# A change to a kernel

A Trainium2 kernel in raw Bass. Each change is traced through the code before it is run; then its result is given, and at the end why.

## The inputs

From the reference program:

~~~python
D_MODEL = 1024
BATCH = 1
SEQ = 1024
DEPTH = 1
DEC_BATCH = 1
DEC_SEQ = 32
PAST_LEN = 512
CHUNK = 64
N_META = 16
D_RG = 1024
N_RG_HEADS = 16
RG_HEAD_DIM = D_RG // N_RG_HEADS
RG_CONV = 4
RG_C = 8.0
D_CV = 1024
CV_CONV = 31
D_MIX = D_RG + D_CV
D_IN = 2 * D_RG + 3 * D_CV
EPS = 1e-6
kernel_name = 'hymba_rglru_conformer_stream_step'
_drawn_inputs = setup_inputs
def setup_inputs(seed: int = 0) -> dict:
    key = jax.random.key(seed)
    ks = jax.random.split(key, 24)
    f32 = jnp.float32
    nrm = lambda k, s, sc: jax.random.normal(k, s, f32) * sc
    u = jax.random.uniform(ks[12], (DEPTH, D_RG), f32, 0.9, 0.999)
    a0 = u ** (1.0 / RG_C)
    lam = jnp.log(a0) - jnp.log1p(-a0)
    return {
        'x_prompt': nrm(ks[0], (BATCH, SEQ, D_MODEL), 1.0),
        'x_sample': nrm(ks[1], (DEC_BATCH, DEC_SEQ, D_MODEL), 1.0),
        'state_rg_h': nrm(ks[2], (DEPTH, DEC_BATCH, D_RG), 0.5),
        'state_rg_conv': nrm(ks[3], (DEPTH, DEC_BATCH, RG_CONV - 1, D_RG), 1.0),
        'state_cv_conv': nrm(ks[4], (DEPTH, DEC_BATCH, CV_CONV - 1, D_CV), 0.5),
        'meta_tokens': nrm(ks[5], (N_META, D_MODEL), 1.0),
        'pre_norm_g': 1.0 + nrm(ks[6], (DEPTH, D_MODEL), 0.02),
        'w_in': nrm(ks[7], (DEPTH, D_MODEL, D_IN), D_MODEL ** -0.5),
        'rg_conv_w': nrm(ks[8], (DEPTH, RG_CONV, D_RG), RG_CONV ** -0.5),
        'rg_conv_b': nrm(ks[9], (DEPTH, D_RG), 0.02),
        'rg_wa': nrm(ks[10], (DEPTH, N_RG_HEADS, RG_HEAD_DIM, RG_HEAD_DIM), RG_HEAD_DIM ** -0.5),
        'rg_ba': nrm(ks[11], (DEPTH, D_RG), 0.02),
        'rg_wx': nrm(ks[13], (DEPTH, N_RG_HEADS, RG_HEAD_DIM, RG_HEAD_DIM), RG_HEAD_DIM ** -0.5),
        'rg_bx': nrm(ks[14], (DEPTH, D_RG), 0.02),
        'rg_lambda': lam,
        'cv_conv_w': nrm(ks[15], (DEPTH, CV_CONV, D_CV), CV_CONV ** -0.5),
        'cv_conv_b': nrm(ks[16], (DEPTH, D_CV), 0.02),
        'cv_ln_g': 1.0 + nrm(ks[17], (DEPTH, D_CV), 0.02),
        'cv_ln_b': nrm(ks[18], (DEPTH, D_CV), 0.02),
        'cv_w_pw2': nrm(ks[19], (DEPTH, D_CV, D_CV), D_CV ** -0.5),
        'cv_b_pw2': nrm(ks[20], (DEPTH, D_CV), 0.02),
        'w_out': nrm(ks[21], (DEPTH, D_MIX, D_MODEL), D_MIX ** -0.5),
        'post_norm_g': 1.0 + nrm(ks[22], (DEPTH, D_MODEL), 0.02),
    }
def setup_inputs(seed=0):
    import zlib
    import numpy as np
    out = dict(_drawn_inputs(seed))
    spreads = {}
    factors = {'rg_ba': 8.0,
     'rg_bx': 8.0,
     'cv_conv_b': 2.737,
     'cv_ln_g': 4.788,
     'cv_ln_b': 5.623,
     'cv_b_pw2': 3.459,
     'post_norm_g': 3.99}
    for name, (base, spread) in spreads.items():
        noise = np.random.default_rng([zlib.crc32(name.encode()), seed]).standard_normal(out[name].shape)
        drawn = base * np.exp(spread * noise) if base else spread * noise
        out[name] = __import__('jax').numpy.asarray(drawn.astype(out[name].dtype))
    for name, factor in factors.items():
        out[name] = (out[name] * factor).astype(out[name].dtype)
    return out
~~~

## The kernel

This version passes the check below. Parts that the changes do not touch are left out, as marked.

~~~python
from contextlib import ExitStack
import numpy as np
import concourse.bass as bass
from concourse import mybir
from concourse.alu_op_type import AluOpType as ALU
F32 = mybir.dt.float32
F32R = mybir.dt.float32r
ACT = mybir.ActivationFunctionType
P = 128
D = 1024
KT = D // P
META, SEQ, DEC = 16, 1024, 32
T = META + SEQ + DEC
TO = SEQ + DEC
EPS = 1e-6
XCH = [(0, 358), (358, 358), (716, 356)]
OCH = 352
assert sum(n for _, n in XCH) == T and 3 * OCH == TO
# ... lines 19 to 22 left out
R_CH = R_LEN // 3
# ... lines 24 to 26 left out
CW = 31
CPAD = CW - 1
V_SAMPLE_IN = CPAD + META + SEQ + CPAD
V_IN = V_SAMPLE_IN + DEC
C_LEN = SEQ + CPAD + DEC
C_SAMPLE = SEQ + CPAD
C_CH = C_LEN // 3
assert 3 * C_CH == C_LEN and META + C_LEN + CPAD == V_IN
P_CW, P_RW, P_RB, P_BA, P_BX, P_LAM, P_CB, P_LG, P_LB, P_B2, P_PG, P_H0, P_RS, P_CS = (
    0, 31, 35, 36, 37, 38, 39, 40, 41, 42, 43, 44, 45, 48)
PAR = P_CS + CPAD
Q_CW, Q_BA, Q_BX, Q_SP, Q_NSP = PAR, PAR + CW, PAR + CW + 1, PAR + CW + 2, PAR + CW + 3
PARQ = Q_NSP + 1
O_HP, O_HS, O_RP, O_RS, O_CP, O_CS = 0, 1, 2, 5, 8, 38
NOUT = O_CS + CPAD
SECTIONS = ["g", "v", "x", "gc", "gr"]
COLUMN = {"x": 0, "gr": 1, "v": 2, "g": 3, "gc": 4}
NS = len(SECTIONS)
ORDER = {s: i for i, s in enumerate(SECTIONS)}
WSLOT = {"g": 0, "v": 1, "x": 2, "gc": 0, "gr": 1}
# ... lines 47 to 60 stand in the diff
          cv_ln_g, cv_ln_b, cv_w_pw2, cv_b_pw2, w_out, post_norm_g,
          y_prompt, y_sample, rg_h_p, rg_c_p, cv_c_p, rg_h_s, rg_c_s, cv_c_s):
    top = [(nc.sbuf_base + 31) // 32 * 32]
    def take(nbytes):
        at = top[0]
        top[0] = at + (nbytes + 31) // 32 * 32
        assert top[0] <= nc.sbuf_usable_end, (top[0], nc.sbuf_usable_end)
        return at
    def at(name, shape, dt, offset):
# ... lines 70 to 75 stand in the diff
    conv_out = at("conv_out", [KT, C_LEN], F32, conv_at)
    yc_lo = at("yc_lo", [KT, C_LEN], F32R, conv_at)
    wstage_at = take(2 * 4 * D)
    wstage = at("wstage", [2, KT, P], F32, wstage_at)
    w_hi = new("w_hi", [2, KT, P], F32R)
    w_lo = new("w_lo", [2, KT, P], F32R)
    w2_at = take(2 * 4 * D)
    w2_hi = at("w2_hi", [KT, P], F32R, w2_at)
    w2_lo = at("w2_lo", [KT, P], F32R, w2_at + 4 * D)
    par = new("par", [KT, PARQ])
    ident = new("ident", [P])
    mean_w = new("mean_w", [P])
    eps_col = new("eps_col", [1])
    WHI = [w_hi[:, 0], w_hi[:, 1], w2_hi[:, :, :]]
    WLO = [w_lo[:, 0], w_lo[:, 1], w2_lo[:, :, :]]
    arena = top[0]
    def phase(start):
        spot = [start]
        def put(name, shape, dt=F32):
            o = spot[0]
            spot[0] = (o + 4 * int(np.prod(shape)) + 31) // 32 * 32
            assert spot[0] <= nc.sbuf_usable_end, (name, spot[0], nc.sbuf_usable_end)
            return at(name, shape, dt, o)
        return put, spot
    put, spot = phase(conv_at)
# ... lines 101 to 105 left out
    put, spot = phase(arena)
# ... lines 107 to 131 left out
    par_rows = at("par_rows", [D], F32, arena)
    put2, spot2 = phase(cv_bufs)
    sqs = put2("sqs", [4, C_LEN])
    rstd_at = spot2[0]
    rstd_b = put2("rstd_b", [C_LEN])
    silu_l = at("silu_l", [2, TO], F32, cv_bufs)
    state_rows = at("state_rows", [D], F32, rstd_at)
    assert arena + 4 * KT * TO <= cv_bufs
# ... lines 140 to 150 stand in the diff
    ctx = ExitStack()
    with ctx:
        def sem(name):
            return ctx.enter_context(nc.semaphore(name))
# ... lines 155 to 171 left out
        w_loaded = [sem("w_loaded0"), sem("w_loaded1")]
# ... lines 173 to 175 left out
        late_los = sem("late_los")
        proj = sem("proj")
# ... lines 178 to 183 left out
        gr_read = sem("gr_read")
        gates = sem("gates")
        gates_read = sem("gates_read")
# ... lines 187 to 216 left out
        centred = sem("centred")
        squared = sem("squared")
        sq_used = sem("sq_used")
        sq_paired = sem("sq_paired")
        var_done = sem("var_done")
        ln_rstd = sem("ln_rstd")
# ... lines 223 to 228 stand in the diff
        st_out = sem("st_out")
        silu_loaded = [sem("silu_loaded0"), sem("silu_loaded1")]
        pw = sem("pw")
        yc = sem("yc")
        yr_in = sem("yr_in")
        yh = sem("yh")
        yl = sem("yl")
        oproj = sem("oproj")
# ... lines 237 to 250 stand in the diff
        xp_v = x_prompt.rearrange("b t d -> (b t) d")
        xs_v = x_sample.rearrange("b t d -> (b t) d")
        first = P - META
        x_tiles = [[(0, meta_tokens, 0, META), (META, xp_v, 0, first)]]
        for t in range(1, 8):
            x_tiles.append([(0, xp_v, first + (t - 1) * P, P)])
        x_tiles.append([(0, xp_v, SEQ - META, META), (META, xs_v, 0, DEC)])
        x_rows = [P] * 8 + [META + DEC]
# ... lines 259 to 263 left out
        out_tiles = [[(0, P), (128, P), (256, P)], [(384, P), (512, P), (640, P)],
# ... lines 265 to 271 left out
        def _(sp):
# ... lines 273 to 340 left out
            with sp.Fori(0, 2) as p:
                for h in range(2):
# ... lines 343 to 346 left out
                    sp.wait_ge(late_los, p * 2 + N_PW - N_IN + 3 + h)
# ... lines 348 to 354 left out
            for h in range(2):
                sp.wait_ge(yc, 4 + h + 1)
                sp.dma_start(silu_l[:, h], silu_spill[6 + h]).then_inc(silu_loaded[h], 16)
                sp.wait_ge(late_los, N_PW - N_IN + 7 + h)
                load_w(h, w_out_v[:, (1 - h) * KT:(2 - h) * KT, 0:P])
            with sp.Fori(1, KT) as e:
                for h in range(2):
# ... lines 362 to 381 stand in the diff
            pool.memset(mean_w[:, :], 1.0 / D).then_inc(consts, 1)
            pool.memset(eps_col[:, :], EPS).then_inc(consts, 1)
# ... lines 384 to 386 left out
            pool.affine_select(out=ident[:, :], in_=ident[:, :], compare_op=ALU.not_equal, fill=1.0,
                               base=0, pattern=[[-1, P]], channel_multiplier=1).then_inc(consts, 1)
            for row, src in par_src:
                n = src.shape[0]
                pool.dma_start(par_rows[row:row + n, :], src).then_inc(par_loaded, 16)
# ... lines 392 to 395 left out
            TT = pool.tensor_tensor
            def take_wait():
                pool.sem_inc(pool_steps, 1)
            def w_lo_part(slot, stage, n):
                pool.wait_ge(w_his, n)
                TT(WLO[slot], wstage[:, stage], WHI[slot], ALU.subtract).then_inc(w_los, 1)
# ... lines 402 to 422 left out
            def tile(c, b, fst, second):
                add_one(c + 1)
                w_lo_part(0, 1, c * NS + 6)
                conv_input(c + 1, 1 - b)
                w_lo_part(1, 0, c * NS + 7)
                w_lo_part(2, 0, c * NS + 8)
                rg_low(c)
                if not fst:
                    y_part(c - 1, c)
                w_lo_part(0, 0, c * NS + 9)
                w_lo_part(1, 1, c * NS + 10)
                if not fst:
                    pool.wait_ge(conv_done, c + 1)
                    if second:
                        TT(csum[:, :], conv_out[:, 0, :], conv_out[:, 1, :], ALU.add).then_inc(csummed, 1)
                    else:
                        pool.wait_ge(csummed, c - 1)
                        take_wait()
                        TT(csum[:, :].rearrange("p (a n) -> p a n", a=1), csum[:, :].rearrange("p (a n) -> p a n", a=1),
                           conv_out[:, bass.ds(c, 1), :], ALU.add).then_inc(csummed, 1)
# ... lines 443 to 447 left out
            pool.memset(rg_in[:, R_SAMPLE_IN + DEC:R_IN + 1], 0.0).then_inc(pads, 1)
# ... lines 449 to 451 left out
            w_lo_part(0, 0, 4)
            conv_input(0, 0)
            w_lo_part(1, 1, 5)
# ... lines 455 to 457 left out
            with pool.Fori(1, KT // 2 - 1) as i:
                tile(i * 2 + 1, 1, False, False)
# ... lines 460 to 467 stand in the diff
                   ALU.subtract).then_inc(v_lo[0], 1)
            y_part(KT - 1, KT - 1 + 3)
            pool.wait_ge(st_rows, 2)
            for dst, row, n in ((rg_h_p[0], O_HP, 1), (rg_h_s[0], O_HS, 1), (rg_c_p[0, 0], O_RP, RPAD),
                                (rg_c_s[0, 0], O_RS, RPAD), (cv_c_p[0, 0], O_CP, CPAD),
                                (cv_c_s[0, 0], O_CS, CPAD)):
                pool.dma_start(dst, state_rows[row:row + n, :]).then_inc(st_out, 16)
            pool.wait_ge(st_out, 16 * 6)
        @block.tensor
        def _(pe):
# ... lines 478 to 481 left out
            def chunk(s, j, bank=None):
                bank = (BANK[s] + j) % 8 if bank is None else bank
                c0, n = (META + j * OCH, OCH) if s in ("gr", "gc") else XCH[j]
                w = WSLOT[s]
                for k in range(KT):
                    mm = product(ps[:, bank, 0:n], WHI[w][:, k], WLO[w][:, k],
                                 act_hi[:, k, c0:c0 + n], act_lo[:, k, c0:c0 + n], k == 0, k == KT - 1)
                mm.then_inc(proj, 1)
            def turn_x(t):
                rows = x_rows[t]
# ... lines 492 to 494 left out
                for k in range(KT):
                    mm = pe.transpose(ps[:, X_BANK[t % 3] + k // 4, k % 4 * P:k % 4 * P + rows],
                                      x_norm[0:rows, t % 2, k * P:(k + 1) * P], ident[0:rows, 0:rows])
                mm.then_inc(x_turned, 1)
            def gate_chunk(j, banks=(GATE_R_BANK, GATE_I_BANK)):
                for m, bank in enumerate(banks):
                    mm = product(ps[:, bank, 0:R_CH], gate_h[:, m], gate_l[:, m],
# ... lines 502 to 552 left out
            for k in range(KT):
                mm = pe.transpose(ps[:, 3 + 4 * (k // 4), k % 4 * P:k % 4 * P + PAR],
                                  par_rows[0:PAR, k * P:(k + 1) * P], ident[0:PAR, 0:PAR])
            mm.then_inc(par_turned, 1)
            pe.wait_ge(w_los, 2)
            for j in range(3):
                chunk("v", j)
            pe.wait_ge(par_ready, 1)
            tile(0, True)
            with pe.Fori(1, KT - 1) as c:
# ... lines 563 to 570 stand in the diff
            for j in range(3):
                chunk("gc", j)
            pe.wait_ge(gr_read, c)
            pe.wait_ge(csummed, KT - 1)
            for j in range(3):
                mm = pe.matmul(ps[:, 1 + j, 0:C_CH], mean_w[:, :], csum[:, j * C_CH:(j + 1) * C_CH],
                               start=True, stop=True)
            mm.then_inc(mean_done, 1)
# ... lines 579 to 584 stand in the diff
                    pe.wait_ge(squared, k + 1)
                else:
                    pe.wait_ge(sq_paired, k // 2 - 1)
                for j in range(3):
                    mm = pe.matmul(ps[:, 4 + j, 0:C_CH], mean_w[:, :], sqs[:, k % 4, j * C_CH:(j + 1) * C_CH],
# ... lines 590 to 597 stand in the diff
            pe.wait_ge(gwl, 2 * c + 2)
            gate_chunk(0, (4, 5))
            def pw_pair(p, fst):
# ... lines 601 to 607 stand in the diff
                        pe.wait_ge(yc, p * 2 + h - 1)
                    for k in range(KT):
                        if fst:
                            if k in LO_POOL:
                                pe.wait_ge(v_lo[0], 2 * LO_POOL.index(k) + 2)
                            else:
                                pe.wait_ge(v_lo[1], 2 * LO_DVE.index(k) + 2)
                        for j in range(3):
                            mm = product(ps[:, 4 * h + j, 0:OCH], WHI[h][:, k], WLO[h][:, k],
                                         act_hi[:, k, j * OCH:(j + 1) * OCH],
                                         act_lo[:, k, j * OCH:(j + 1) * OCH], k == 0, k == KT - 1)
                    mm.then_inc(pw, 1)
                    if fst:
                        pe.wait_ge(gr_read, KT - 1 + 3)
                        pe.wait_ge(gates_read, 6 * KT - 4 + 2 * h)
# ... lines 623 to 626 left out
            pe.wait_ge(gates_read, 6 * KT)
# ... lines 628 to 630 left out
            for k in range(KT):
                mm = pe.transpose(ps[0:NOUT, 3 + 4 * (k // 4), k % 4 * P:(k % 4 + 1) * P],
                                  states[:, k, :], ident[:, :])
            mm.then_inc(st_turned, 1)
            halves = [(act_hi, yc_lo), (act_lo, yr_lo)]
            def o_steps(h, k, j, start, stop):
                hi, lo = halves[h]
# ... lines 638 to 643 stand in the diff
                for k in range(KT):
                    pe.wait_ge(yl, h * KT + k + 1)
                    for j in range(3):
                        mm = o_steps(h, k, j, h == 0 and k == 0, h == 1 and k == KT - 1)
                        if h == 1 and k == KT - 1:
# ... lines 649 to 691 stand in the diff
            def take_wait():
                act.sem_inc(act_steps, 1)
            def w_hi_part(slot, stage):
                A(WHI[slot], wstage[:, stage], ACT.Copy).then_inc(w_his, 1)
            act.preload_act_table(ACT.Sqrt)
            act.wait_ge(consts, 6)
            def x_stats(t):
                rows = x_rows[t]
# ... lines 700 to 702 left out
                A(sq_junk[0:rows, :], x_in[0:rows, t % 4, :], ACT.Square,
                  accum_out=sums[0:rows, t:t + 1]).then_inc(x_ss, 1)
                act.wait_ge(x_ss, t + 1)
                A(sums[0:rows, t:t + 1], sums[0:rows, t:t + 1], ACT.Sqrt, scale=1.0 / D,
                  bias=eps_col[0:rows, :]).then_inc(x_rt, 1)
            def x_hi_part(t):
                rows = x_rows[t]
# ... lines 710 to 732 left out
            def gate_tanh(d):
# ... lines 734 to 737 left out
                A(tanh_g[:, 0:716].rearrange("p (j n) -> p j n", j=2), ps[:, 4:6, 0:358], ACT.Tanh,
                  scale=0.5).then_inc(g_read, 1)
# ... lines 740 to 755 left out
            def rg_setup(c, b, fst, reuse):
                if reuse:
                    act.wait_ge(h_done, 2 * c - 2)
                    take_wait()
                A(par_rg[:, b:b + 1, :], par[:, bass.ds(c, 1), :], ACT.Copy).then_inc(par_rg_set, 1)
# ... lines 761 to 763 left out
                for i in range(2):
                    r = slice(64 * i, 64 * i + 64)
                    act.wait_ge(gatew_loaded, 64)
                    A(gate_h[r, :, 64 * i:64 * i + 64], gate_w[r, :, bass.ds(c, 1), :], ACT.Copy)\
# ... lines 768 to 771 left out
                A(rg_in[:, RPAD + META + SEQ:R_SAMPLE_IN], par_rg[:, b, P_RS:P_RS + RPAD], ACT.Copy)\
                    .then_inc(st_read, 1)
            def root(c):
# ... lines 775 to 781 stand in the diff
                A(rg_in[:, RPAD + 716:RPAD + META + SEQ], ps[:, 0, 0:324], ACT.Copy).then_inc(x_read, 1)
                A(rg_in[:, R_SAMPLE_IN:R_SAMPLE_IN + DEC], ps[:, 0, 324:356], ACT.Copy).then_inc(x_read, 1)
# ... lines 784 to 787 left out
                A(rg_x[:, :], rg_in[:, 0:R_LEN], ACT.Identity, scale=par_rg[:, b, P_RW:P_RW + 1],
                  bias=par_rg[:, b, P_RB:P_RB + 1]).then_inc(rtap0, 1)
            def rg_high(c):
                act.wait_ge(rtaps, 3 * c + 3)
                A(rg_xh[:, :], rg_x[:, :], ACT.Copy).then_inc(rgxh, 1)
            def silu_of_gc(c, n, fst):
                act.wait_ge(proj, n + 3)
# ... lines 795 to 798 left out
            def gates_chunk(c, b, j, banks=(GATE_R_BANK, GATE_I_BANK)):
                cols = slice(j * R_CH, (j + 1) * R_CH)
                for m, (bank, dst, bias) in enumerate(zip(banks, (ra, rd), (Q_BA, Q_BX))):
                    act.wait_ge(gates, 6 * c + 2 * j + m + 1)
                    A(dst[:, cols], ps[:, bank, 0:R_CH], ACT.Tanh, scale=0.5,
                      bias=par_rg[:, b, bias:bias + 1]).then_inc(gates_read, 1)
            def decay(c, b, fst):
# ... lines 806 to 809 left out
                A(rb[:, :], ra[:, :], ACT.Tanh, scale=par_rg[:, b, Q_SP:Q_SP + 1],
                  bias=par_rg[:, b, Q_SP:Q_SP + 1]).then_inc(th_done, 1)
                act.wait_ge(th_done, c + 1)
                A(ra[:, :], ra[:, :], ACT.Exp, scale=par_rg[:, b, Q_NSP:Q_NSP + 1],
                  bias=par_rg[:, b, Q_NSP:Q_NSP + 1]).then_inc(a_done, 1)
                act.wait_ge(a_done, c + 1)
                A(rc[:, :], ra[:, :], ACT.Square).then_inc(a2_done, 1)
            def tile(c, b, fst, last):
                n = c * (3 * NS) + 6
                act.preload_act_table(ACT.Silu)
                gate_tanh(c + 1)
                act.wait_ge(w_loaded[1], c * 32 + 48)
                w_hi_part(0, 1)
                cv_setup(c + 1, 1 - b, not fst)
                rg_setup(c, b, fst, not fst)
                copy_v(c + 1, 1 - b)
                act.wait_ge(w_loaded[0], c * 48 + 64)
                w_hi_part(1, 0)
                rg_input(c, b, n + 6, fst)
                if not fst:
                    root(c - 1)
                act.wait_ge(w_loaded[0], c * 48 + 80)
                w_hi_part(2, 0)
                rg_high(c)
                silu_of_gc(c, n + 9, fst)
                act.wait_ge(w_loaded[0], c * 48 + 96)
                w_hi_part(0, 0)
                if not fst:
                    act.wait_ge(h_done, 2 * c)
                    act.wait_ge(b_done, c)
                gates_chunk(c, b, 0)
                act.wait_ge(proj, n + 15)
                if not fst:
                    act.wait_ge(yr_out, 16 * c)
                act.wait_ge(w_loaded[1], c * 32 + 64)
                w_hi_part(1, 1)
                gates_chunk(c, b, 1)
                gates_chunk(c, b, 2, (5, 6))
                A(y_rg[:, :].rearrange("p (j n) -> p j n", j=3), ps[:, 1:4, 0:OCH], ACT.Silu)\
                    .then_inc(gr_read, 1)
                decay(c, b, fst)
            gate_tanh(0)
            act.wait_ge(w_loaded[0], 48)
# ... lines 853 to 857 left out
            act.wait_ge(w_loaded[1], 32)
            w_hi_part(1, 1)
            tile(0, 0, True, False)
            with act.Fori(0, KT // 2 - 1) as i:
# ... lines 862 to 864 left out
            n = c * (3 * NS) + 6
            rg_setup(c, 1, False, True)
# ... lines 867 to 874 stand in the diff
                act.wait_ge(proj, n + 7 + j)
                act.wait_ge(yr_out, 16 * c)
                A(y_rg[:, j * OCH:(j + 1) * OCH], ps[:, LAST_GR_BANK[j], 0:OCH], ACT.Silu)\
                    .then_inc(gr_read, 1)
            for k in range(KT):
                act.wait_ge(centred, k + 1)
# ... lines 881 to 888 stand in the diff
            act.wait_ge(ln_rstd, 1)
            A(rstd_b[:, :], rstd_b[:, :], ACT.Exp, scale=-0.5).then_inc(ln_rstd, 1)
            act.preload_act_table(ACT.Silu)
            for k in range(KT + 1):
                if k < KT:
# ... lines 894 to 908 stand in the diff
            act.wait_ge(b_done, c)
            gates_chunk(c, 1, 0, (4, 5))
            def pw_weights(p):
                for h in range(2):
                    act.wait_ge(pw, p * 2 + h + 1)
                    act.wait_ge(w_loaded[h], p * 16 + 16 * ((3 if h == 0 else 2) * KT + 2))
                    w_hi_part(h, h)
# ... lines 916 to 924 left out
            for i in range(2):
                A(state_rows[0:NOUT, i * 512:(i + 1) * 512], ps[0:NOUT, 3 + 4 * i, :], ACT.Copy)\
                    .then_inc(st_rows, 1)
            act.wait_ge(pw, KT)
            for k in range(KT):
                act.wait_ge(yc, k + 1)
                A(act_hi[:, k, 0:TO], conv_out[:, k, 0:TO], ACT.Copy).then_inc(yh, 1)
            act.wait_ge(yr_in, 16)
            for k in range(KT):
                A(act_lo[:, k, 0:TO], yr[:, k, :], ACT.Copy).then_inc(yh, 1)
            def o_chunk(e, j, fst, tokens=0):
                c0, n = YCH[j]
                act.wait_ge(oproj, e * 3 + j + 1)
                act.wait_ge(par_ready, 1)
                A(o_t[:, bass.ds(e, 1), c0:c0 + n], ps[:, j, 0:n], ACT.Copy,
                  scale=par[:, bass.ds(e, 1), P_PG:P_PG + 1].rearrange("p a n -> p (a n)"))\
                    .then_inc(o_copied, 1)
                if not (fst and j == 0):
                    act.wait_ge(o_ssq, e * 3 + j)
# ... lines 944 to 971 stand in the diff
            def w_lo_part(slot, stage, hi_count):
                dve.wait_ge(w_his, hi_count)
                TT(WLO[slot], wstage[:, stage], WHI[slot], ALU.subtract).then_inc(late_los, 1)
            def x_norm_part(t):
                rows = x_rows[t]
                dve.wait_ge(x_rt, t + 1)
                dve.reciprocal(sums[0:rows, t:t + 1], sums[0:rows, t:t + 1]).then_inc(x_rs, 1)
# ... lines 979 to 983 left out
                STT(out=x_norm[0:rows, t % 2, :], in0=x_in[0:rows, t % 4, :], scalar=sums[0:rows, t:t + 1],
                    in1=g_bcast[0:rows, :], op0=ALU.mult, op1=ALU.mult).then_inc(x_normed, 1)
            def x_lo_part(t):
                rows = x_rows[t]
                b = X_BANK[t % 3]
                dve.wait_ge(x_hi, t + 1)
                src = ps[:, b:b + 2, :].rearrange("p b (k t) -> p (b k) t", t=P)[:, :, 0:rows]
# ... lines 991 to 1028 left out
            def tap(d, b, k):
                src, w = cv_in[:, b, META + k:META + k + C_LEN], par_cv[:, b, Q_CW + k:Q_CW + k + 1]
                if k > 0:
                    dve.wait_ge(taps, d * CPAD + k)
                if k == 0:
                    TS(acc[:, :], src, w, par_cv[:, b, P_CB:P_CB + 1], ALU.mult, ALU.add).then_inc(taps, 1)
                elif k < CPAD:
                    STT(out=acc[:, :], in0=src, scalar=w, in1=acc[:, :], op0=ALU.mult,
                        op1=ALU.add).then_inc(taps, 1)
                else:
                    STT(out=conv_out[:, bass.ds(d, 1), :].rearrange("p a n -> p (a n)"), in0=src, scalar=w,
                        in1=acc[:, :], op0=ALU.mult, op1=ALU.add).then_inc(conv_done, 1)
            def some_taps(d, b, first, end):
                for k in range(first, end):
                    tap(d, b, k)
# ... lines 1044 to 1068 left out
            def b_part(c):
                dve.wait_ge(root_done, c + 1)
                TT(rc[:, :], rc[:, :], rd[:, :], ALU.mult).then_inc(b_done, 1)
            def scan(c, b):
                dve.wait_ge(b_done, c + 1)
                dve.tensor_tensor_scan(rb[:, 0:META + SEQ], ra[:, 0:META + SEQ], rc[:, 0:META + SEQ], 0.0,
                                       ALU.mult, ALU.add).then_inc(h_done, 1)
                dve.tensor_tensor_scan(rb[:, R_SAMPLE:R_SAMPLE + DEC], ra[:, R_SAMPLE:R_SAMPLE + DEC],
                                       rc[:, R_SAMPLE:R_SAMPLE + DEC], par_rg[:, b, P_H0:P_H0 + 1],
                                       ALU.mult, ALU.add).then_inc(h_done, 1)
            def save_h(c):
                dve.wait_ge(h_done, 2 * c + 2)
                for o, i in ((O_HP, META + SEQ - 1), (O_HS, R_SAMPLE + DEC - 1)):
                    dve.tensor_copy(states[:, bass.ds(c, 1), o:o + 1],
                                    rb[:, i:i + 1].rearrange("p (a n) -> p a n", a=1)).then_inc(h_saved, 1)
# ... lines 1084 to 1097 left out
            def tile(c, b, fst, at):
                d, o = c + 1, 1 - b
                conv_start(d, o, False)
                gate_low(c)
                tap(d, o, 3)
                for k in range(4, CW):
                    if not fst and k == at + 3:
                        b_part(c - 1)
                    if not fst and k == at + 4:
                        scan(c - 1, 1 - b)
                    if not fst and k == at + 5:
                        save_h(c - 1)
                    if not fst and at <= k < at + 3:
                        rtap(c, b, k - at + 1)
                    if k == at + 3:
                        save_rg(c)
                    if k == 26:
                        ix_part(c)
                    if k == 28:
# ... lines 1117 to 1130 stand in the diff
            c = KT - 1
            dve.wait_ge(cv_saved, 2 * KT)
            dve.wait_ge(conv_done, KT)
            dve.wait_ge(csummed, KT - 2)
            TT(csum[:, :], csum[:, :], conv_out[:, c, :], ALU.add).then_inc(csummed, 1)
            gate_low(c)
# ... lines 1137 to 1156 stand in the diff
                   ALU.subtract).then_inc(v_lo[1], 1)
            for k in range(KT + 3):
                if k < KT:
                    TT(conv_out[:, k, :], conv_out[:, k, :], rstd_b[:, :], ALU.mult).then_inc(z_done, 1)
                if k - 3 in LO_DVE:
                    ln_lo(k - 3)
            w_lo_part(1, 1, N_PW + 2)
            def pw_out(p):
                for h in range(2):
# ... lines 1166 to 1168 left out
                    STT(out=conv_out[:, bass.ds(k, 1), 0:TO].rearrange("p a (j n) -> p (a j) n", j=3),
                        in0=ps[:, 4 * h:4 * h + 3, 0:OCH], scalar=par[:, bass.ds(k, 1), P_B2:P_B2 + 1].rearrange("p a n -> p (a n)"),
                        in1=silu_l[:, h].rearrange("p (j n) -> p j n", j=3), op0=ALU.add,
                        op1=ALU.mult).then_inc(yc, 1)
# ... lines 1173 to 1177 left out
            scan(c, 1)
            save_h(c)
            with dve.Fori(1, KT // 2) as p:
                pw_out(p)
            for k in range(KT):
                dve.wait_ge(yh, k + 1)
                TT(yc_lo[:, k, 0:TO], conv_out[:, k, 0:TO], act_hi[:, k, 0:TO], ALU.subtract).then_inc(yl, 1)
# ... lines 1185 to 1227 stand in the diff
_OUTS = [(1, SEQ, D), (1, DEC, D), (1, 1, D), (1, 1, RPAD, D), (1, 1, CPAD, D),
         (1, 1, D), (1, 1, RPAD, D), (1, 1, CPAD, D)]
def kernel(**inputs):
# ... lines 1231 to 1243 left out
~~~

## The check

Each version is built for the chip and then run in the instruction-level simulator with its race detector on. The run must end, and the outputs must be finite and agree with the reference within bounds. A version can fail by a data race, a semaphore race, a deadlock, NaN or inf, wrong values, a read of memory that it has not written, or a refusal by the build. The simulator fills memory that was never written with NaN and refuses most reads of bytes that still belong to an earlier tile.

## Change 1, to the kernel above

~~~diff
--- before.py
+++ after.py
@@ -47,14 +47,15 @@
 BANK = {"g": 4, "v": 0, "x": 6, "gc": 4, "gr": 1}
 GATE_R_BANK, GATE_I_BANK = 7, 0
 X_BANK = [0, 2, 6]
-LAST_GR_BANK = [7, 3, 7]
+LAST_GR_BANK = [7, 0, 3]
 N_IN = NS * KT
 N_PW = N_IN
 N_OUT = N_IN + KT
 SQ_TILES = [0, 1, 2, 3, 4, 6]
-LO_POOL = [1, 3, 6]
-LO_DVE = [0, 2, 4, 5, 7]
+LO_POOL = [1, 4, 6]
+LO_DVE = [0, 2, 3, 5, 7]
 DER_STEPS = 22
+SS_BANK = [3, 7, 3]
 YCH = [(0, 384), (384, 384), (768, 288)]
 def build(nc, x_prompt, x_sample, state_rg_h, state_rg_conv, state_cv_conv, meta_tokens, pre_norm_g,
           w_in, rg_conv_w, rg_conv_b, rg_wa, rg_ba, rg_wx, rg_bx, rg_lambda, cv_conv_w, cv_conv_b,
@@ -70,6 +71,7 @@
         return nc.alloc_sbuf_tensor_at(name, [P] + shape, dt, offset=offset)
     def new(name, shape, dt=F32):
         return at(name, shape, dt, take(4 * int(np.prod(shape))))
+    act_hi_at = top[0]
     act_hi = new("act_hi", [KT, T], F32R)
     act_lo = new("act_lo", [KT, T], F32R)
     conv_at = take(4 * KT * C_LEN)
@@ -140,11 +142,14 @@
     yr = at("yr", [KT, TO], F32, arena)
     yr_lo = at("yr_lo", [KT, TO], F32R, arena)
     put3, _ = phase(arena + 4 * KT * TO)
-    o_t = put3("o_t", [KT, TO])
-    ssq = put3("ssq", [TO])
-    rs_o = put3("rs_o", [3, 9])
-    x_res = at("x_res", [2, D], F32, wstage_at)
-    y_out = at("y_out", [2, D], F32, w2_at)
+    o_tok = put3("o_tok", [9, D])
+    rs_o = put3("rs_o", [2, 9])
+    put4, spot = phase(w2_at)
+    o_c = put4("o_c", [2, YCH[0][1]])
+    sq_c = put4("sq_c", [2, YCH[0][1]])
+    assert spot[0] <= w2_at + 2 * 4 * D
+    x_res0 = at("x_res0", [2, D], F32, wstage_at)
+    x_res2 = at("x_res2", [7, D], F32, act_hi_at)
     ps = nc.alloc_psum_tensor("ps", [P, 8, 512], F32)
     silu_spill = nc.dram_tensor("silu_spill", [KT, P, TO], F32, kind="Internal").ap()
     yr_spill = nc.dram_tensor("yr_spill", [KT, P, TO], F32, kind="Internal").ap()
@@ -223,6 +228,7 @@
         z_done = sem("z_done")
         ln_silu = sem("ln_silu")
         v_hi = sem("v_hi")
+        v_hi_pool = sem("v_hi_pool")
         v_lo = [sem("v_lo0"), sem("v_lo1")]
         st_turned = sem("st_turned")
         st_rows = sem("st_rows")
@@ -237,14 +243,13 @@
         half_done = sem("half_done")
         o_copied = sem("o_copied")
         o_sq = sem("o_sq")
-        o_ssq = sem("o_ssq")
-        ss_done = sem("ss_done")
+        o_turned = sem("o_turned")
+        o_placed = sem("o_placed")
         ss_root = sem("ss_root")
         ss_rs = sem("ss_rs")
-        o_turned = sem("o_turned")
         y_ready = sem("y_ready")
-        xr_loaded = [sem("xr_loaded0"), sem("xr_loaded1")]
-        y_stored = [sem("y_stored0"), sem("y_stored1")]
+        xr_loaded = [sem(f"xr_loaded{j}") for j in range(3)]
+        y_stored = sem("y_stored")
         w_in_v = w_in.rearrange("d (k p) e -> p (d k) e", p=P)
         w_pw_v = cv_w_pw2.rearrange("d (k p) e -> p (d k) e", p=P)
         w_out_v = w_out.rearrange("d (h k p) e -> p (d h k) e", h=2, p=P)
@@ -362,20 +367,21 @@
                     sp.wait_ge(late_los, N_OUT - N_IN + 2 * e - 1 + h)
                     after_reg_wait()
                     load_w(h, w_out_v[:, (1 - h) * KT:(2 - h) * KT, bass.ds(e * P, P)])
+            flat = [t for j in out_tiles for t in j]
             sp.wait_ge(late_los, N_OUT - N_IN + 2 * KT)
-            flat = [t for j in out_tiles for t in j]
-            for n, (c0, rows) in enumerate(flat[:2]):
-                sp.dma_start(x_res[0:rows, n], xp_v[c0:c0 + rows, :]).then_inc(xr_loaded[n], 16)
+            for n in range(2):
+                c0, rows = flat[n]
+                sp.dma_start(x_res0[0:rows, n], xp_v[c0:c0 + rows, :]).then_inc(xr_loaded[0], 16)
+            sp.wait_ge(half_done, KT)
+            for n in range(2, 9):
+                c0, rows = flat[n]
+                src, r0 = (xp_v, c0) if c0 < SEQ else (xs_v, 0)
+                sp.dma_start(x_res2[0:rows, n - 2], src[r0:r0 + rows, :]).then_inc(xr_loaded[n // 3], 16)
             for n, (c0, rows) in enumerate(flat):
                 dst, r0 = (y_prompt[0], c0) if c0 < SEQ else (y_sample[0], 0)
                 sp.wait_ge(y_ready, n + 1)
-                sp.dma_start(dst[r0:r0 + rows, :], y_out[0:rows, n % 2]).then_inc(y_stored[n % 2], 16)
-                if n + 2 < len(flat):
-                    c2, rows2 = flat[n + 2]
-                    src, r2 = (xp_v, c2) if c2 < SEQ else (xs_v, 0)
-                    sp.dma_start(x_res[0:rows2, n % 2], src[r2:r2 + rows2, :]).then_inc(xr_loaded[n % 2], 16)
-            sp.wait_ge(y_stored[0], 16 * 5)
-            sp.wait_ge(y_stored[1], 16 * 4)
+                sp.dma_start(dst[r0:r0 + rows, :], o_tok[0:rows, n]).then_inc(y_stored, 16)
+            sp.wait_ge(y_stored, 16 * len(flat))
         @block.gpsimd
         def _(pool):
             pool.memset(ident[:, :], 0.0).then_inc(consts, 1)
@@ -460,8 +466,12 @@
                 tile(i * 2 + 2, 0, False, False)
             rg_low(KT - 1)
             y_part(KT - 2, KT - 1)
+            pool.wait_ge(proj, 3 * N_IN)
             for i, k in enumerate(LO_POOL):
-                pool.wait_ge(v_hi, 2 * k + 2)
+                pool.wait_ge(ln_silu, k + 1)
+                pool.tensor_copy(act_hi[:, k, 0:SEQ], conv_out[:, k, 0:SEQ]).then_inc(v_hi_pool, 1)
+                pool.tensor_copy(act_hi[:, k, SEQ:TO], conv_out[:, k, C_SAMPLE:C_LEN]).then_inc(v_hi_pool, 1)
+                pool.wait_ge(v_hi_pool, 2 * i + 2)
                 TT(act_lo[:, k, 0:SEQ], conv_out[:, k, 0:SEQ], act_hi[:, k, 0:SEQ],
                    ALU.subtract).then_inc(v_lo[0], 1)
                 TT(act_lo[:, k, SEQ:TO], conv_out[:, k, C_SAMPLE:C_LEN], act_hi[:, k, SEQ:TO],
@@ -563,8 +573,10 @@
                 tile(c, False)
             c = KT - 1
             pe.wait_ge(w_los, c * NS + 3)
-            pe.wait_ge(gates_read, 6 * c)
-            for j in range(3):
+            pe.wait_ge(gates_read, 6 * c - 2)
+            for j in (1, 2, 0):
+                if j == 0:
+                    pe.wait_ge(gates_read, 6 * c)
                 chunk("x", j)
             pe.wait_ge(w_los, N_IN - 1)
             pe.wait_ge(x_read, 3 * c + 1)
@@ -579,6 +591,7 @@
             pe.wait_ge(w_los, N_IN)
             pe.wait_ge(x_read, 3 * c + 3)
             chunk("gr", 0, LAST_GR_BANK[0])
+            chunk("gr", 1, LAST_GR_BANK[1])
             pe.wait_ge(gc_read, KT)
             for k in SQ_TILES:
                 if k < 4:
@@ -590,8 +603,6 @@
                                    start=(k == 0), stop=(k == SQ_TILES[-1]))
                 mm.then_inc(sq_used, 1)
             pe.wait_ge(centred, KT)
-            chunk("gr", 1, LAST_GR_BANK[1])
-            pe.wait_ge(gr_read, c + 1)
             chunk("gr", 2, LAST_GR_BANK[2])
             pe.wait_ge(ln_rstd, 1)
             pe.wait_ge(rgxl, c + 1)
@@ -601,7 +612,7 @@
                 for h in range(2):
                     pe.wait_ge(late_los, p * 2 + N_PW - N_IN + h + 1)
                     if fst:
-                        pe.wait_ge(centred, KT)
+                        pe.wait_ge(gr_read, KT - 1 + 2)
                         if h == 1:
                             pe.wait_ge(gates_read, 6 * KT - 4)
                     else:
@@ -638,6 +649,33 @@
                 c0, n = YCH[j]
                 return product(ps[:, j, 0:n], WHI[h][:, k], WLO[h][:, k],
                                hi[:, k, c0:c0 + n], lo[:, k, c0:c0 + n], start, stop)
+            def turn_out(e, j, fst, last):
+                pe.wait_ge(o_sq, e * 3 + j + 1)
+                if not fst:
+                    pe.wait_ge(o_placed, e * 3 + j - 2)
+                for i, (c0, rows) in enumerate(out_tiles[j]):
+                    pe.transpose(ps[0:rows, 4 + j, i * P:(i + 1) * P],
+                                 o_c[:, j % 2, i * P:i * P + rows], ident[:, :])
+                for i, (c0, rows) in enumerate(out_tiles[j]):
+                    mm = pe.matmul(ps[0:rows, SS_BANK[j], 3 * j + i:3 * j + i + 1],
+                                   sq_c[:, j % 2, i * P:i * P + rows], mean_w[:, 0:1],
+                                   start=(fst and j < 2 and i == 0), stop=last, skip_group_check=True)
+                mm.then_inc(o_turned, 1)
+            def o_tile(e, last):
+                for h in range(2):
+                    pe.wait_ge(late_los, e * 2 + N_OUT - N_IN + 1 + h)
+                    for j in range(3):
+                        if h == 0:
+                            pe.wait_ge(o_sq, e * 3 - 2 + j)
+                        for k in range(KT):
+                            mm = o_steps(h, k, j, h == 0 and k == 0, h == 1 and k == KT - 1)
+                        if h == 1:
+                            mm.then_inc(oproj, 1)
+                            if j > 0:
+                                turn_out(e, j - 1, False, last)
+                    if h == 0:
+                        mm.then_inc(half_done, 1)
+                turn_out(e, 2, False, last)
             pe.wait_ge(yc, KT)
             for h in range(2):
                 pe.wait_ge(late_los, N_OUT - N_IN + 1 + h)
@@ -649,43 +687,12 @@
                             mm.then_inc(oproj, 1)
                 if h == 0:
                     mm.then_inc(half_done, 1)
+            pe.wait_ge(st_rows, 2)
+            for j in range(3):
+                turn_out(0, j, True, False)
             with pe.Fori(1, KT - 1) as e:
-                for h in range(2):
-                    pe.wait_ge(late_los, e * 2 + N_OUT - N_IN + 1 + h)
-                    for j in range(3):
-                        if h == 0:
-                            pe.wait_ge(o_sq, e * 3 - 2 + j)
-                        for k in range(KT):
-                            mm = o_steps(h, k, j, h == 0 and k == 0, h == 1 and k == KT - 1)
-                        if h == 1:
-                            mm.then_inc(oproj, 1)
-                    if h == 0:
-                        mm.then_inc(half_done, 1)
-            e = KT - 1
-            def turn_out(j):
-                pe.wait_ge(o_ssq, 3 * e + j + 1)
-                for i, (c0, rows) in enumerate(out_tiles[j]):
-                    mm = pe.matmul(ps[0:rows, 3, i:i + 1], ssq[:, c0:c0 + rows], mean_w[:, 0:1],
-                                   start=(i == 0), stop=True, skip_group_check=True)
-                mm.then_inc(ss_done, 1)
-                for i, (c0, rows) in enumerate(out_tiles[j]):
-                    n = 3 * j + i
-                    if n >= 2:
-                        pe.wait_ge(y_ready, n - 1)
-                    for k in range(KT):
-                        mm = pe.transpose(ps[0:rows, 4 + 2 * (n % 2) + k // 4, k % 4 * P:(k % 4 + 1) * P],
-                                          o_t[:, k, c0:c0 + rows], ident[:, :])
-                    mm.then_inc(o_turned, 1)
-            pe.wait_ge(late_los, N_OUT - N_IN + 2 * KT)
-            for j in range(3):
-                pe.wait_ge(o_sq, 3 * e - 2 + j)
-                for h in range(2):
-                    for k in range(KT):
-                        mm = o_steps(h, k, j, h == 0 and k == 0, h == 1 and k == KT - 1)
-                mm.then_inc(oproj, 1)
-                if j > 0:
-                    turn_out(j - 1)
-            turn_out(2)
+                o_tile(e, False)
+            o_tile(KT - 1, True)
         @block.scalar
         def _(act):
             A = act.activation
@@ -775,7 +782,7 @@
                 act.wait_ge(q_done, c + 1)
                 A(rc[:, :], rc[:, :], ACT.Sqrt, scale=0.25).then_inc(root_done, 1)
             def rg_input(c, b, n, fst):
-                act.wait_ge(proj, n + 2)
+                act.wait_ge(proj, n + (3 if isinstance(c, int) and c == KT - 1 else 2))
                 A(rg_in[:, RPAD:RPAD + 716].rearrange("p (j n) -> p j n", j=2), ps[:, 6:8, 0:358],
                   ACT.Copy).then_inc(x_read, 1)
                 act.wait_ge(proj, n + 3)
@@ -867,8 +874,6 @@
             rg_input(c, 1, n, False)
             silu_of_gc(c, n + 3, False)
             rg_high(c)
-            root(c - 1)
-            act.preload_act_table(ACT.Silu)
             act.wait_ge(w_loaded[0], 16 * (3 * KT + 1))
             w_hi_part(0, 0)
             def last_silu(j):
@@ -881,8 +886,8 @@
                 if k >= 4:
                     act.wait_ge(sq_used, k - 3)
                 A(sqs[:, k % 4, :], conv_out[:, k, :], ACT.Square).then_inc(squared, 1)
-                if k == 1:
-                    last_silu(0)
+            root(c - 1)
+            act.preload_act_table_set("natural_log_exp_and_others")
             act.wait_ge(sq_used, len(SQ_TILES))
             A(rstd_b[:, :].rearrange("p (j n) -> p j n", j=3), ps[:, 4:7, 0:C_CH], ACT.Ln,
               bias=eps_col[:, :]).then_inc(ln_rstd, 1)
@@ -894,15 +899,17 @@
                     act.wait_ge(z_done, k + 1)
                     A(conv_out[:, k, :], conv_out[:, k, :], ACT.Silu, scale=par[:, k, P_LG:P_LG + 1],
                       bias=par[:, k, P_LB:P_LB + 1]).then_inc(ln_silu, 1)
-                if k == 0:
+                if k == 3:
+                    last_silu(0)
                     last_silu(1)
-                    last_silu(2)
+                if k == 1:
                     act.wait_ge(proj, 3 * N_IN)
-                if k >= 1:
+                if k >= 1 and k - 1 in LO_DVE:
                     act.wait_ge(ln_silu, k)
                     A(act_hi[:, k - 1, 0:SEQ], conv_out[:, k - 1, 0:SEQ], ACT.Copy).then_inc(v_hi, 1)
                     A(act_hi[:, k - 1, SEQ:TO], conv_out[:, k - 1, C_SAMPLE:C_LEN], ACT.Copy)\
                         .then_inc(v_hi, 1)
+            last_silu(2)
             act.wait_ge(w_loaded[1], 16 * (2 * KT + 1))
             w_hi_part(1, 1)
             act.wait_ge(h_done, 2 * c)
@@ -944,28 +951,46 @@
                 if tokens:
                     act.wait_ge(ss_root, tokens)
                 A(ps[:, 3, 0:n], ps[:, j, 0:n], ACT.Square).then_inc(o_sq, 1)
-            act.wait_ge(st_rows, 2)
-            act.wait_ge(st_out, 16 * 6)
             n_loads = [3 * KT + 1 + KT // 2, 2 * KT + 1 + KT // 2]
+            def o_chunk(e, j, fst):
+                c0, n = YCH[j]
+                act.wait_ge(oproj, e * 3 + j + 1)
+                if not (fst and j < 2):
+                    act.wait_ge(o_turned, e * 3 + (0, -1, 1)[j])
+                take_wait()
+                A(o_c[:, j % 2:j % 2 + 1, 0:n], ps[:, j:j + 1, 0:n], ACT.Copy,
+                  scale=par[:, bass.ds(e, 1), P_PG:P_PG + 1].rearrange("p a n -> p (a n)"))\
+                    .then_inc(o_copied, 1)
+                A(sq_c[:, j % 2, 0:n], ps[:, j, 0:n], ACT.Square).then_inc(o_sq, 1)
             def o_tile(e, fst):
                 act.wait_ge(half_done, e + 1)
                 act.wait_ge(w_loaded[0], e * 16 + 16 * (n_loads[0] + 1))
                 w_hi_part(0, 0)
                 for j in range(3):
                     o_chunk(e, j, fst)
-                act.wait_ge(w_loaded[1], e * 16 + 16 * (n_loads[1] + 1))
-                w_hi_part(1, 1)
+                    if j == 1 and not fst:
+                        act.wait_ge(oproj, e * 3 + 3)
+                        act.wait_ge(w_loaded[1], e * 16 + 16 * (n_loads[1] + 1))
+                        w_hi_part(1, 1)
+                if fst:
+                    act.wait_ge(w_loaded[1], 16 * (n_loads[1] + 1))
+                    w_hi_part(1, 1)
             o_tile(0, True)
             with act.Fori(1, KT - 1) as e:
                 o_tile(e, False)
             e = KT - 1
             act.preload_act_table(ACT.Sqrt)
+            def roots(j):
+                act.wait_ge(o_turned, 3 * e + j + 1)
+                for i, (c0, rows) in enumerate(out_tiles[j]):
+                    n = 3 * j + i
+                    A(rs_o[0:rows, 0, n:n + 1], ps[0:rows, SS_BANK[j], n:n + 1], ACT.Sqrt,
+                      bias=eps_col[0:rows, :]).then_inc(ss_root, 1)
             for j in range(3):
-                o_chunk(e, j, False, tokens=3 * j)
-                act.wait_ge(ss_done, j + 1)
-                for i, (c0, rows) in enumerate(out_tiles[j]):
-                    A(rs_o[0:rows, 0, 3 * j + i:3 * j + i + 1], ps[0:rows, 3, i:i + 1], ACT.Sqrt,
-                      bias=eps_col[0:rows, :]).then_inc(ss_root, 1)
+                o_chunk(e, j, False)
+                if j > 0:
+                    roots(j - 1)
+            roots(2)
         @block.vector
         def _(dve):
             STT, TT, TS = dve.scalar_tensor_tensor, dve.tensor_tensor, dve.tensor_scalar
@@ -1117,14 +1142,14 @@
                         q_part(c)
                     tap(d, o, k)
             conv_start(0, 0, True)
-            some_taps(0, 0, 3, 26)
+            some_taps(0, 0, 3, 22)
             for k in range(1, RW):
                 rtap(0, 0, k)
-                tap(0, 0, 25 + k)
-            some_taps(0, 0, 29, CW)
+                tap(0, 0, 21 + k)
+            some_taps(0, 0, 25, CW)
             tile(0, 0, True, 4)
-            tile(1, 1, False, 6)
-            tile(2, 0, False, 7)
+            tile(1, 1, False, 4)
+            tile(2, 0, False, 6)
             with dve.Fori(1, KT // 2 - 1) as i:
                 tile(i * 2 + 1, 1, False, 8)
                 tile(i * 2 + 2, 0, False, 8)
@@ -1137,20 +1162,20 @@
             for k in range(1, RW):
                 rtap(c, 1, k)
             save_rg(c)
-            b_part(c - 1)
-            scan(c - 1, 0)
-            save_h(c - 1)
             dve.wait_ge(mean_done, 1)
             for k in range(KT):
                 t = conv_out[:, k, :].rearrange("p (j n) -> p j n", j=3)
                 TT(t, t, ps[:, 1:4, 0:C_CH], ALU.subtract).then_inc(centred, 1)
-            for i, k in enumerate((4, 6)):
+            for k in (4, 6):
                 dve.wait_ge(squared, k + 2)
                 TT(sqs[:, k % 4, :], sqs[:, k % 4, :], sqs[:, k % 4 + 1, :], ALU.add).then_inc(sq_paired, 1)
             w_lo_part(0, 0, N_PW + 1)
+            b_part(c - 1)
+            scan(c - 1, 0)
+            save_h(c - 1)
             dve.wait_ge(ln_rstd, 2)
             def ln_lo(k):
-                dve.wait_ge(v_hi, 2 * k + 2)
+                dve.wait_ge(v_hi, 2 * LO_DVE.index(k) + 2)
                 TT(act_lo[:, k, 0:SEQ], conv_out[:, k, 0:SEQ], act_hi[:, k, 0:SEQ],
                    ALU.subtract).then_inc(v_lo[1], 1)
                 TT(act_lo[:, k, SEQ:TO], conv_out[:, k, C_SAMPLE:C_LEN], act_hi[:, k, SEQ:TO],
@@ -1185,43 +1210,40 @@
             for k in range(KT):
                 dve.wait_ge(yh, KT + k + 1)
                 TT(yr_lo[:, k, :], yr[:, k, :], act_lo[:, k, 0:TO], ALU.subtract).then_inc(yl, 1)
-            def add_squares(e, j, fst):
-                c0, n = YCH[j]
-                dve.wait_ge(o_sq, e * 3 + j + 1)
-                if fst:
-                    dve.tensor_copy(ssq[:, c0:c0 + n], ps[:, 3, 0:n]).then_inc(o_ssq, 1)
-                else:
-                    dve.wait_ge(o_ssq, e * 3 + j - 2)
-                    TT(ssq[:, c0:c0 + n], ssq[:, c0:c0 + n], ps[:, 3, 0:n], ALU.add).then_inc(o_ssq, 1)
-            def o_tile(e, fst):
+            def place(e, j):
+                dve.wait_ge(o_turned, e * 3 + j + 1)
+                n = len(out_tiles[j])
+                if j == 2:
+                    n -= 1
+                    dve.tensor_copy(o_tok[0:DEC, 8:9, bass.ds(e * P, P)],
+                                    ps[0:DEC, 6:7, n * P:(n + 1) * P])
+                dve.tensor_copy(o_tok[:, 3 * j:3 * j + n, bass.ds(e * P, P)],
+                                ps[:, 4 + j, 0:n * P].rearrange("p (a n) -> p a n", n=P)).then_inc(o_placed, 1)
+            w_lo_part(0, 0, N_OUT + 3)
+            for j in range(3):
+                place(0, j)
+            w_lo_part(1, 1, N_OUT + 4)
+            with dve.Fori(1, KT - 1) as e:
                 w_lo_part(0, 0, e * 2 + N_OUT + 3)
-                for j in range(3):
-                    add_squares(e, j, fst)
+                for j in range(2):
+                    place(e, j)
                 w_lo_part(1, 1, e * 2 + N_OUT + 4)
-            o_tile(0, True)
-            with dve.Fori(1, KT - 1) as e:
-                o_tile(e, False)
+                place(e, 2)
             e = KT - 1
-            def finish(j):
+            for j in range(3):
+                place(e, j)
+                dve.wait_ge(o_placed, 3 * e + j + 1)
+                dve.wait_ge(xr_loaded[j], 16 * 3)
                 for i, (c0, rows) in enumerate(out_tiles[j]):
                     n = 3 * j + i
                     dve.wait_ge(ss_root, n + 1)
                     dve.reciprocal(rs_o[0:rows, 1, n:n + 1], rs_o[0:rows, 0, n:n + 1]).then_inc(ss_rs, 1)
+                for i, (c0, rows) in enumerate(out_tiles[j]):
+                    n = 3 * j + i
                     dve.wait_ge(ss_rs, n + 1)
-                    dve.wait_ge(o_turned, n + 1)
-                    dve.wait_ge(xr_loaded[n % 2], 16 * (n // 2 + 1))
-                    if n >= 2:
-                        dve.wait_ge(y_stored[n % 2], 16 * (n // 2))
-                    b = 4 + 2 * (n % 2)
-                    STT(out=y_out[0:rows, n % 2].rearrange("p (b n) -> p b n", b=2), in0=ps[0:rows, b:b + 2, :],
-                        scalar=rs_o[0:rows, 1, n:n + 1],
-                        in1=x_res[0:rows, n % 2].rearrange("p (b n) -> p b n", b=2), op0=ALU.mult,
-                        op1=ALU.add).then_inc(y_ready, 1)
-            for j in range(3):
-                add_squares(e, j, False)
-                if j > 0:
-                    finish(j - 1)
-            finish(2)
+                    x = x_res0[0:rows, n] if n < 2 else x_res2[0:rows, n - 2]
+                    STT(out=o_tok[0:rows, n], in0=o_tok[0:rows, n], scalar=rs_o[0:rows, 1, n:n + 1], in1=x,
+                        op0=ALU.mult, op1=ALU.add).then_inc(y_ready, 1)
 _INS = ["x_prompt", "x_sample", "state_rg_h", "state_rg_conv", "state_cv_conv", "meta_tokens", "pre_norm_g",
         "w_in", "rg_conv_w", "rg_conv_b", "rg_wa", "rg_ba", "rg_wx", "rg_bx", "rg_lambda", "cv_conv_w",
         "cv_conv_b", "cv_ln_g", "cv_ln_b", "cv_w_pw2", "cv_b_pw2", "w_out", "post_norm_g"]
~~~

### Trace

1. The hunks in order, without judgement.
 - Constants: `LAST_GR_BANK` becomes [7, 0, 3], one tile swaps between `LO_POOL` and `LO_DVE`, and `SS_BANK` is added.
 - Layout: `act_hi_at` is added. `o_tok`, `o_c`, `sq_c`, `x_res0` and `x_res2` replace `o_t`, `ssq`, `x_res` and `y_out`.
 - Semaphores: `v_hi_pool`, `o_placed` and a third `xr_loaded` are added; `o_ssq` and `ss_done` go; `y_stored` is single.
 - SP: residual loads up front, stores from `o_tok`.
 - Pool: makes its own `act_hi` tiles.
 - PE: last x order 1, 2, 0; gr chunks moved; per-tile output transposes with sums of squares in banks 3 and 7.
 - ACT: `rg_input` wait, `root` moved, `last_silu` moved, new `o_chunk`; the waits on `st_rows` and `st_out` go.
 - DVE: tap positions, later `b_part`/`scan`, `place`, new finish.

2. Last x chunks. Gates of c-1 read banks 7, 0 (j=0, 1), then 5, 6 (j=2). `6 * c - 2` frees banks 7 and 0 for j=1, 2, and `6 * c` frees bank 6 for j=0. With c = 7, `rg_input` waits for proj n+3, so banks 6 and 7 are complete whatever the order. Closed.

3. Gr banks. gr 0 and gr 1 use banks 7 and 0 after `x_read, 3 * c + 3`. gr 2 uses bank 3 after `centred, KT`, when DVE has finished reading the mean in banks 1 to 3. The first pw group (banks 0 to 2) waits for `gr_read` 7+2 = 9, so gr 1 in bank 0 has been read. The later wait of 10, after the h=0 group, is met by `last_silu(2)` after the ACT loop, which needs nothing from pw. Closed.

4. Does the moved `root(c - 1)` make a cycle? ACT squares need `centred`, and from k=4 also `sq_used`. DVE gives `centred` and `sq_paired` before its `b_part(c - 1)`. PE gives `sq_used` without `root`. DVE's `w_lo_part(0, 0, N_PW + 1)` needs a `w_hi_part` placed before the squares. ACT then runs `root`, and DVE runs `b_part`, `scan`, `save_h`. No cycle appears.

5. Pool tiles 1, 4, 6. Pool waits for `proj, 3 * N_IN`, so PE is done with the old `act_hi`, then for `ln_silu, k + 1`, and after the copies for `v_hi_pool, 2 * i + 2`. PE waits for `v_lo[0]` 2, 4, 6, which follow the copies. DVE tiles wait for v_hi 2, 4, 6, 8, 10, and ACT issues exactly those ten. SBUF operands are legal for Pool. Closed.

6. `o_c` slots. e=0: j=2 reuses slot 0 after `o_turned` 1. e=3: j=0 waits for 9 (e=2, j=2), j=1 for 8 (e=2, j=1), j=2 for 10 (e=3, j=0). e=7: 21, 20, 22. Each is the slot's previous reader. `o_c` plus `sq_c` take 2·3072 = 6144 of 8192 bytes at `w2_at`, whose last x reads ended before `proj` 3·N_IN. Closed.

7. Does the weight refresh stall? At e=3 ACT does j=0 and j=1, then waits for `oproj` 12. PE issues h=1 j=2 after `turn_out(e, 0)`, which needs only `o_sq` 10 and `o_placed` 7. PE's `turn_out(e, 1)` needs `o_sq` 11, already issued. WHI[1] is overwritten only after all three h=1 groups. DVE's `w_lo_part(1, 1)` sits after `place(e, 1)`, which does not depend on that weight. Closed.

8. Sums in PSUM. Bank 3 holds columns 0-2 and 6-8, bank 7 columns 3-5. `start` is set at e=0 for j=0 and j=1, i=0, on all four quadrants. The Trainium skill's PSUM page says this clears the whole bank's bits, and that later matmuls overwrite clear bits and add where set. So j=2 at e=0 overwrites and e≥1 adds. The out-projection uses banks 0-2 and the transposes 4-6, so no other `start` hits 3 or 7 after `st_rows, 2`.
 Collision in bank 3: `roots(0)` precedes `o_chunk(e, 2)` on ACT, and `turn_out(e, 2)` waits for that chunk's square; the PSUM page calls ACT's queue strict FIFO. Closed.

9. `place`: DVE copies banks 4, 5, 6 into `o_tok` tiles 0-2, 3-5, 6-8; the 32-row tile is taken separately from columns 256:384. PE reuses bank 4 at e=3 after `o_placed` 7 = (e=2, j=0). The separate copy has no increment of its own; the later copy on the same FIFO carries it. Shapes agree.

10. Residuals. `x_res2` takes 7·4096 = 28672 of `act_hi`'s 34304 bytes, loaded after `half_done, KT`, the last read of `act_hi` (h=0 of e=7). `xr_loaded[j]` gets three loads each and DVE waits for 48. Closed.

11. `o_tok` memory. It starts at arena + 33792 and takes 9·4096 = 36864, ending at arena + 70656. Its first writer is `place(0, 0)` on DVE. Which earlier tenants lie there? `assert arena + 4 * KT * TO <= cv_bufs` puts `cv_bufs` at arena + 33792 or later, and `state_rows` is at `rstd_at` = `cv_bufs` + 4·1086·4 = + 17376, so at least arena + 51168.
 Upper bound: the fixed buffers sum to 68608 + 34752 + 5·8192 (wstage 1, w_hi 1, w_lo 1, w2 1 make four, so 4·8192 = 32768) + 3616 + 512 + 512 + 32.

12. Correction of that sum: with four 8192 blocks it is 140800. The SBUF page gives about 208 KiB usable, 212992 bytes, so at most 72192 lie above arena. `rstd_b` needs 4344 bytes, so `rstd_at` is at most about arena + 67848, below 70656. `state_rows` and `o_tok` therefore overlap wherever `cv_bufs` falls, within tiles 4 to 8. The deleted ACT wait for `st_out` before the old `o_t` fits that.

13. Who orders the store of `state_rows` before `place`? Pool issues six DMAs `pool.dma_start(dst, state_rows[row:row + n, :]).then_inc(st_out, 16)` after `st_rows, 2`, and then `pool.wait_ge(st_out, 16 * 6)` as its last line, with no increment following it. PE's new `pe.wait_ge(st_rows, 2)` says only that ACT wrote `state_rows`; it does not say the DMAs read it. DVE waits for `o_turned`, which rests on `o_sq`, `oproj` and `st_rows`. No printed line other than Pool's own waits for `st_out`. The DMA page names the completion semaphore as the order available. Some middle lines of SP, PE, ACT and DVE are left out; no printed count there involves `st_out`.
 So DVE's writes of `o_tok` and the DMA reads are unordered. In time the stores probably end long before, since the first out-projection work lies between, so the values would be right; a detector working by ordering would still report it.

14. Weighing. The bank and slot counts close, and no deadlock or wrong value was found. The one open fault is the removed `st_out` wait with `o_tok` laid over `state_rows`, a write after an unordered DMA read. It exists on every schedule as a missing order, though its overlap in time is unlikely. The forecast is a data race, with some room for a left-out wait or a detector that looks only at time.

Verdict before the run: it fails with a data race (chance of passing: 30 in 100).

### Result

The version failed with a data race.

~~~text
RaceCondition: Single-core race (core 0)
WRITE(o_tok_96) without proper synchronization with prior op READ(state_rows_93) that updates st_out to 16, but this WRITE only waited on st_out >= 0. The prior op is SDMA packets on SWDGE queue 0 (qPoolDynamic) engines 0,1,2,3,4,5,6,7,8,9,10,11,12,13,14,15 (#18 on engine 0).
Prior Instruction I-671 :  PL DMACopy wait:S[st_rows]>=2 out=[dt.float32@out_2_set:[[64, 16], [1, 1], [1, 64]]] in=[dt.float32@state_rows_93_set:[[1024, 1], [64, 16], [1, 64]]] queue=qPoolDynamic mode=Copy oob_is_err=True cce_op=AluOpType.bypass single_packet=False ant_dge_precooked=False  update:S[st_out]+=16
Current Instruction I-4819 : DVE TensorCopy wait:S[o_turned]>=3 out=[dt.float32@o_tok_96_set+8192:[[9216, 32], [1, 128]]] in=[dt.float32@ps_set+3328:[[4096, 32], [1, 128]]] 
~~~

## Trying a fix

Step 13 found this fault: I-671 is Pool's `rg_h_p` store, the first of six reads of `state_rows`, and I-4819 is the untagged 32-row copy in `place(0, 2)`, whose `o_turned` 3 supplies no order on `st_out`. DVE must wait for 96 before its first `o_tok` write.

~~~diff
--- before.py
+++ after.py
@@ -1221,4 +1221,5 @@
                                 ps[:, 4 + j, 0:n * P].rearrange("p (a n) -> p a n", n=P)).then_inc(o_placed, 1)
             w_lo_part(0, 0, N_OUT + 3)
+            dve.wait_ge(st_out, 16 * 6)
             for j in range(3):
                 place(0, j)
~~~

The wait orders all six stores before every `o_tok` write, and through `o_placed` and `o_turned` before ACT's late `rs_o` writes. Pool's stores depend only on work already behind `st_rows`, so no cycle should arise. No count or space changes. The remaining risk is a second fault hidden behind the first, such as an unsignalled 32-row copy or the sums in banks 3 and 7; a pass is more likely than not. Chance of passing: 72 in 100.

The patched version passed the check.

The run confirms that the added wait closes the reported race and that no second fault stops the check; the patched version was not run on a chip. It cures the fault. That DVE "must wait for 96 before its first `o_tok` write" is stricter than the fault needs: I-4819 writes the first 512 bytes of tile 8, at arena + 66560, so the 4096 bytes of `state_rows` start above arena + 62464, while tiles 0 to 5, written by `place(0, 0)` and `place(0, 1)`, end at arena + 58368. A wait before `place(0, 2)` would order the overlaid bytes too; the patch also holds back the two earlier calls. ACT's old place before the output projection would also do. Pool also finishes `y_part(KT - 1, KT - 1 + 3)` before its stores.

## Why change 1 failed

The deciding rule, that a DMA's full completion count, not a partial one, shows that it is done with its bytes, is on the Trainium skill's DMA page. Before the change `act.wait_ge(st_out, 16 * 6)` held back ACT, the first writer of `o_t` at the same base.

On a chip. It has no such order either, but much work lies between, so corrupted state outputs are possible and unlikely; not run.

The trace in hindsight. The forecast was right, and for the real cause: steps 11 to 13 found the overlay and the missing `st_out` order.

Step 11's "5·8192" should be 4·8192 = 32768, as step 12 says; 140800, 72192 and 67848 recount correctly.

The failing run settles that no left-out line orders that first store before the write of tile 8, and that tile 8 is overlaid. Step 13's "the stores probably end long before" was a guess and stays unproven. Step 9 rested on the partly printed `out_tiles`; the message's 32 rows agree for tile 8. The patched version's pass agrees with the steps that closed the banks, slots and waits.

To carry over. When a buffer is replaced by one at the same address but written first by another engine, list every wait deleted with the old writer. Check that the new writer waits, itself or through a chain of semaphores, for the full completion count of DMAs still reading the overlaid bytes.
